# A change to a kernel

A Trainium2 kernel in Tile. Each change is traced through the code before it is run; then its result is given, and at the end why.

## The inputs

From the reference program:

~~~python
D_MODEL = 1024
BATCH = 1
SEQ = 256
DEPTH = 2
N_MIXERS = 2
MOBA_HEADS = 16
MOBA_HEAD_DIM = D_MODEL // MOBA_HEADS
MOBA_BLOCK = 256
MOBA_TOPK = 3
MOBA_QCHUNK = 128
GMLP_EXPAND = 6
GMLP_DV = GMLP_EXPAND * D_MODEL // 2
GMLP_GROUPS = 8
GMLP_GROUP_DIM = GMLP_DV // GMLP_GROUPS
GMLP_CHUNK = 128
MOE_GROUPS = 8
MOE_EXPERTS_PER_GROUP = 8
MOE_EXPERTS = MOE_GROUPS * MOE_EXPERTS_PER_GROUP
MOE_TOPK = 2
MOE_D_EXPERT = D_MODEL // 4
MOE_ROW_BLOCK = 128
LN_EPS = 1e-5
DEEPNORM_ALPHA = (2.0 * DEPTH) ** 0.25
DEEPNORM_BETA = (8.0 * DEPTH) ** -0.25
N_MOBA_LAYERS = (DEPTH + 1) // 2
N_GMLP_LAYERS = DEPTH // 2
kernel_name = "hybrid_moba_gmlp_hmoe_deepnorm"
_drawn_inputs = setup_inputs
def setup_inputs(seed: int = 0) -> dict:
    key = jax.random.key(seed)
    ks = jax.random.split(key, 24)
    D, E, F = D_MODEL, MOE_EXPERTS, MOE_D_EXPERT
    nrm = lambda k, shape, s: jax.random.normal(k, shape, jnp.float32) * s
    return {
        "x": nrm(ks[0], (BATCH, SEQ, D), 1.0),
        "moba_w_qkv": nrm(ks[1], (N_MOBA_LAYERS, D, 3 * D), D ** -0.5),
        "moba_w_o": nrm(ks[2], (N_MOBA_LAYERS, D, D), D ** -0.5 * DEEPNORM_BETA),
        "gmlp_w_in": nrm(ks[3], (N_GMLP_LAYERS, D, 2 * GMLP_DV), D ** -0.5),
        "gmlp_b_in": nrm(ks[4], (N_GMLP_LAYERS, 2 * GMLP_DV), 0.02),
        "gmlp_ln_g": 1.0 + nrm(ks[5], (N_GMLP_LAYERS, GMLP_DV), 0.02),
        "gmlp_ln_b": nrm(ks[6], (N_GMLP_LAYERS, GMLP_DV), 0.02),
        "gmlp_w_s": nrm(ks[7], (N_GMLP_LAYERS, GMLP_GROUPS, GMLP_CHUNK, GMLP_CHUNK), GMLP_CHUNK ** -0.5),
        "gmlp_b_s": 1.0 + nrm(ks[8], (N_GMLP_LAYERS, GMLP_GROUPS, GMLP_CHUNK), 0.02),
        "gmlp_w_out": nrm(ks[9], (N_GMLP_LAYERS, GMLP_DV, D), GMLP_DV ** -0.5 * DEEPNORM_BETA),
        "ln1_g": 1.0 + nrm(ks[10], (DEPTH, D), 0.02),
        "ln1_b": nrm(ks[11], (DEPTH, D), 0.02),
        "ln2_g": 1.0 + nrm(ks[12], (DEPTH, D), 0.02),
        "ln2_b": nrm(ks[13], (DEPTH, D), 0.02),
        "moe_w_grp": nrm(ks[14], (DEPTH, D, MOE_GROUPS), D ** -0.5),
        "moe_b_grp": nrm(ks[15], (DEPTH, MOE_GROUPS), 0.01),
        "moe_w_rt": nrm(ks[16], (DEPTH, D, E), D ** -0.5),
        "moe_b_rt": nrm(ks[17], (DEPTH, E), 0.01),
        "moe_w1": nrm(ks[18], (DEPTH, E, D, F), D ** -0.5),
        "moe_w3": nrm(ks[19], (DEPTH, E, D, F), D ** -0.5),
        "moe_w2": nrm(ks[20], (DEPTH, E, F, D), F ** -0.5 * DEEPNORM_BETA),
    }
def setup_inputs(seed=0):
    import zlib
    import numpy as np
    out = dict(_drawn_inputs(seed))
    spreads = {}
    factors = {'gmlp_b_in': 7.782,
     'gmlp_ln_g': 38.866,
     'gmlp_ln_b': 37.2,
     'gmlp_b_s': 28.008,
     'moe_b_grp': 27.353,
     'moe_b_rt': 23.525}
    for name, (base, spread) in spreads.items():
        noise = np.random.default_rng([zlib.crc32(name.encode()), seed]).standard_normal(out[name].shape)
        drawn = base * np.exp(spread * noise) if base else spread * noise
        out[name] = __import__('jax').numpy.asarray(drawn.astype(out[name].dtype))
    for name, factor in factors.items():
        out[name] = (out[name] * factor).astype(out[name].dtype)
    return out
~~~

## The kernel

This version passes the check below.

~~~python
from collections import deque
from contextlib import ExitStack
import concourse.bass as bass
import concourse.tile as tile
from concourse import mybir
from concourse._compat import with_exitstack
from concourse.masks import make_identity
F32 = mybir.dt.float32
BF16 = mybir.dt.bfloat16
I32 = mybir.dt.int32
U32 = mybir.dt.uint32
AF = mybir.ActivationFunctionType
OP = mybir.AluOpType
AX = mybir.AxisListType
PSUM = bass.MemoryType.PSUM
SP = mybir.EngineType.SP
P = 128
D = 1024
T = 256
NT = T // P
KC = D // P
DEPTH = 2
HEADS = 16
DV = 3072
NCH = DV // P
GG = 8
NE = 64
EG = 8
CAP = 32
ND = 1
NMAIN = NE - ND
NB = -(-NMAIN // 4)
NTAIL = 4
NBT = NB + NTAIL
STAT = 8
STARTS = [4 * b for b in range(NB)] + [NMAIN + 4 * b for b in range(NTAIL)]
EPS = 1e-5
ALPHA = (2.0 * DEPTH) ** 0.25
SCALE = 64.0 ** -0.5
NEG = -3.0e38
RING = 23
LATE = 4
FAR = 16384
@with_exitstack
def trunk(ctx: ExitStack, tc: tile.TileContext, t, out):
    nc = tc.nc
    const = ctx.enter_context(tc.tile_pool(name="const", bufs=1))
    small = ctx.enter_context(tc.tile_pool(name="small", bufs=2))
    ring = ctx.enter_context(tc.tile_pool(name="ring", bufs=1))
    psA = ctx.enter_context(tc.tile_pool(name="psA", bufs=2, space=PSUM))
    psB = ctx.enter_context(tc.tile_pool(name="psB", bufs=2, space=PSUM))
    psY = ctx.enter_context(tc.tile_pool(name="psY", bufs=4, space=PSUM))
    def bank(pool, tag):
        return pool.tile([P, 512], F32, tag=tag, name=tag)
    idle = deque(range(RING))
    held = {}
    def slot(late=False):
        i = idle.pop() if late else idle.popleft()
        s = ring.tile([P, 2048], F32, tag=f"s{i}", name=f"s{i}")
        held[id(s)] = (i, s)
        return s
    def drop(*slots):
        for s in slots:
            idle.append(held.pop(id(s))[0])
    def piece(src):
        w = slot()
        nc.sync.dma_start(w, src)
        return w
    def by_k(w):
        return w.rearrange("p (k f) -> p k f", k=KC)
    def by_k4(w):
        return w.rearrange("p (k f) -> p k f", k=4)
    def by_c(w):
        return w.rearrange("p (c n) -> p c n", c=2)
    def by_a(w):
        return w.rearrange("p (a d) -> p a d", a=NT)
    def row_bc(src, n):
        return bass.AP(tensor=src.tensor, offset=src.offset, ap=[[0, P], [1, n]])
    flip = [0]
    def copy(o, i):
        flip[0] ^= 1
        if flip[0]:
            nc.vector.tensor_copy(o, i)
        else:
            nc.scalar.copy(o, i)
    xT_slot = slot()
    xT = by_k(xT_slot)
    wq = slot()
    for i in range(4):
        nc.sync.dma_start(xT[:, 2 * i:2 * i + 2, :], t["xT"][:, 2 * i:2 * i + 2, :])
        nc.sync.dma_start(wq[:, i * 512:(i + 1) * 512], t["wqkv"][0][:, i * 512:(i + 1) * 512])
    qkv_w = [wq] + [piece(t["wqkv"][i]) for i in range(1, 3)]
    x = by_a(slot())
    ident = const.tile([P, P], F32, name="ident")
    make_identity(nc, ident)
    alpha = const.tile([P, P], F32, name="alpha")
    nc.vector.tensor_scalar(alpha, ident, ALPHA, None, op0=OP.mult)
    maskc = const.tile([P, 384], F32, name="maskc")
    nc.gpsimd.memset(maskc, 0.0)
    for c0 in (0, 256):
        nc.gpsimd.affine_select(out=maskc[:, c0:c0 + P], in_=maskc[:, c0:c0 + P], compare_op=OP.is_ge,
                                fill=NEG, base=0, pattern=[[-1, P]], channel_multiplier=1)
    triu_b = const.tile([P, P], BF16, name="triu_b")
    nc.gpsimd.memset(triu_b, 1.0)
    nc.gpsimd.affine_select(out=triu_b, in_=triu_b, compare_op=OP.is_gt, fill=0.0, base=0,
                            pattern=[[1, P]], channel_multiplier=-1)
    ones = const.tile([P, P], F32, name="ones")
    nc.gpsimd.memset(ones, 1.0)
    ones_b = const.tile([P, P], BF16, name="ones_b")
    nc.gpsimd.memset(ones_b, 1.0)
    mhalf = const.tile([P, 1], F32, name="mhalf")
    nc.gpsimd.memset(mhalf, -0.5)
    def iota(out, pattern, base, mult):
        nc.gpsimd.iota(out, pattern=pattern, base=base, channel_multiplier=mult,
                       allow_small_or_imprecise_dtypes=True)
    def ramp(shape, pattern, base, mult, name):
        it = const.tile(shape, F32, name=name)
        iota(it, pattern, base, mult)
        return it
    iota_t = ramp([P, T], [[1, T]], 0, 0, "iota_t")
    iota_s = ramp([P, CAP * STAT], [[1, CAP * STAT]], FAR, 0, "iota_s")
    erow = const.tile([P, NE], F32, name="erow")
    nc.gpsimd.memset(erow, 0.0)
    iota(erow[:, ND:ND + STAT], [[CAP, STAT]], FAR, 0)
    eneg = const.tile([P, NE], F32, name="eneg")
    nc.gpsimd.memset(eneg, 0.0)
    nc.gpsimd.memset(eneg[:, ND:ND + STAT], -1.0e6)
    rev8 = ramp([P, EG], [[-1, EG]], EG, 0, "rev8")
    nib = const.tile([P, NBT], F32, name="nib")
    iota(nib[:, :NB], [[-P, NB]], 0, 0)
    iota(nib[:, NB:], [[-P, NTAIL]], -CAP * NMAIN, 0)
    tokid = ramp([P, NT], [[P, NT]], 0, 1, "tokid")
    eidx = ramp([NE, 1], [[0, 1]], 0, 1, "eidx")
    thr = ramp([NE, 8], [[CAP, 8]], 0, 0, "thr")
    iota80 = ramp([NE, 4 * NBT], [[1, 4 * NBT]], 0, 0, "iota80")
    dense = const.tile([NE, 1], F32, name="dense")
    nc.vector.tensor_scalar(dense, eidx, float(ND), 1.0e4, op0=OP.is_lt, op1=OP.mult)
    stat = const.tile([NE, 1], F32, name="stat")
    nc.vector.tensor_scalar(stat, eidx, float(ND), None, op0=OP.is_ge)
    nc.vector.scalar_tensor_tensor(stat, eidx, float(ND + STAT), stat, op0=OP.is_lt, op1=OP.mult)
    statd = const.tile([NE, 1], F32, name="statd")
    nc.vector.tensor_add(statd, stat, dense)
    nc.vector.tensor_scalar(thr, thr, dense, None, op0=OP.add)
    def load_ln(g, b, l):
        gb = slot()
        nc.sync.dma_start(gb[:, :D], row_bc(t[g][l], D))
        nc.sync.dma_start(gb[:, D:], row_bc(t[b][l], D))
        return gb
    def rsqrt(var):
        ve = small.tile([P, 1], F32, tag="ve", name="ve")
        nc.vector.tensor_scalar(ve, var, EPS, None, op0=OP.add)
        r = small.tile([P, 1], F32, tag="rs", name="rs")
        nc.gpsimd.tensor_tensor(r, ve, mhalf, op=OP.pow)
        return r
    def stats(src, st):
        for h in range(2):
            nc.vector.bn_stats(st[:, h, :], src[h])
    def norm(x, a, s, st, gb, then):
        mv = small.tile([P, 2], F32, tag="mv", name="mv")
        nc.vector.bn_aggr(mv, st)
        rstd = rsqrt(mv[:, 1:2])
        for h in range(2):
            sl = slice(h * 512, (h + 1) * 512)
            y = x[:, a, sl]
            nc.vector.scalar_tensor_tensor(y, s[h], mv[:, 0:1], gb[:, sl], op0=OP.subtract, op1=OP.mult)
            nc.vector.scalar_tensor_tensor(y, y, rstd, gb[:, D + h * 512:D + (h + 1) * 512], op0=OP.mult, op1=OP.add)
            then(a, h)
    def close(x, a, acc, gb, then):
        s = [x[:, a, h * 512:(h + 1) * 512] for h in range(2)]
        for h in range(2):
            nc.vector.scalar_tensor_tensor(s[h], s[h], ALPHA, acc[a][h], op0=OP.mult, op1=OP.add)
        st = small.tile([P, 2, 6], F32, tag="bns", name="bns")
        stats(s, st)
        norm(x, a, s, st, gb, then)
    def transposer(x):
        got = []
        def half(a, h):
            if not got:
                got.append(slot(True))
            xT = by_k(got[0])
            ps = bank(psB, "B")
            for k in range(4):
                kc = 4 * h + k
                nc.tensor.transpose(ps[:, k * P:(k + 1) * P], x[:, a, kc * P:(kc + 1) * P], ident)
            nc.scalar.copy(xT[:, 4 * h:4 * h + 4, a * P:(a + 1) * P], ps.rearrange("p (k t) -> p k t", k=4))
        return got, half
    def attention(xT_slot, x):
        xT = by_k(xT_slot)
        with tc.tile_pool(name="att2", bufs=2) as att2:
            o_slot = slot()
            oT = by_k(o_slot)
            ys = [slot() for _ in range(2)]
            def qkv(g, w):
                y = ys[g % 2]
                qT = y[:, 0:1024].rearrange("p (c j t) -> p c j t", c=2, j=2)
                kT = y[:, 1024:1536].rearrange("p (c t) -> p c t", c=2)
                v = y[:, 1536:2048].rearrange("p (a f) -> p a f", a=NT)
                nc.gpsimd.memset(qT[64:, :, 0, :], 0.0)
                nc.gpsimd.memset(qT[:64, :, 1, :], 0.0)
                for i in range(2):
                    wt = by_k(w[i])
                    for c in range(2):
                        ps = bank(psA, "A")
                        for kc in range(KC):
                            nc.tensor.matmul(ps[:, :T], wt[:, kc, c * P:(c + 1) * P], xT[:, kc, :],
                                             start=(kc == 0), stop=(kc == KC - 1))
                        if i == 0:
                            nc.scalar.mul(qT[:64, c, 0, :], ps[:64, :T], SCALE)
                            nc.scalar.mul(qT[64:, c, 1, :], ps[64:, :T], SCALE)
                        else:
                            nc.vector.tensor_copy(kT[:, c, :], ps[:, :T])
                    drop(w[i])
                wt = by_k(w[2])
                for a in range(NT):
                    ps = bank(psA, "A")
                    for kc in range(KC):
                        nc.tensor.matmul(ps[:, :256], xT[:, kc, a * P:(a + 1) * P], wt[:, kc, :],
                                         start=(kc == 0), stop=(kc == KC - 1))
                    nc.scalar.copy(v[:, a, :], ps[:, :256])
                drop(w[2])
                return qT, kT, v
            def heads(g, c, qT, kT, v, pool, tag):
                ss = [bank(psB, "B") for _ in range(2)]
                for j in range(2):
                    for q, n, o in ((0, P, 0), (1, T, P)):
                        nc.tensor.matmul(ss[j][:, o:o + n], qT[:, c, j, q * P:(q + 1) * P], kT[:, c, :n],
                                         start=True, stop=True)
                pts = []
                for j in range(2):
                    p = att2.tile([P, 384], F32, tag="p", name="p")
                    m = att2.tile([P, 2], F32, tag="m", name="m")
                    nc.vector.tensor_add(p, ss[j][:, :384], maskc)
                    nc.vector.tensor_reduce(m[:, 0:1], p[:, :P], axis=AX.X, op=OP.max, negate=True)
                    nc.vector.tensor_reduce(m[:, 1:2], p[:, P:], axis=AX.X, op=OP.max, negate=True)
                    l = att2.tile([P, 2], F32, tag="l", name="l")
                    nc.scalar.activation(p[:, :P], p[:, :P], AF.Exp, bias=m[:, 0:1], accum_out=l[:, 0:1])
                    nc.scalar.activation(p[:, P:], p[:, P:], AF.Exp, bias=m[:, 1:2], accum_out=l[:, 1:2])
                    nc.vector.reciprocal(l, l)
                    nc.vector.tensor_scalar(p[:, :P], p[:, :P], l[:, 0:1], None, op0=OP.mult)
                    nc.vector.tensor_scalar(p[:, P:], p[:, P:], l[:, 1:2], None, op0=OP.mult)
                    pp = bank(pool, tag)
                    for i in range(3):
                        nc.tensor.transpose(pp[:, i * P:(i + 1) * P], p[:, i * P:(i + 1) * P], ident)
                    pt = att2.tile([P, 384], F32, tag="pt", name="pt")
                    nc.scalar.copy(pt, pp[:, :384])
                    pts.append(pt)
                po = bank(pool, tag)
                for n0, a in ((0, 0), (P, 1)):
                    for j in range(2):
                        f = 128 * c + 64 * j
                        rhs = pts[j][:, :T] if a == 0 else pts[j][:, T:]
                        nc.tensor.matmul(po[64 * j:64 * j + 64, n0:T], v[:, a, f:f + 64], rhs,
                                         start=(a == 0), stop=(a == 1))
                nc.vector.tensor_copy(oT[:, 2 * g + c, :], po[:, :T])
            w = qkv_w
            for g in range(3):
                qkv_g = qkv(g, w)
                if g == 0:
                    nc.sync.dma_start(x, t["x"].rearrange("(a p) d -> p a d", p=P))
                w = [piece(t["wqkv"][3 * (g + 1) + i]) for i in range(3)]
                for c in range(2):
                    heads(g, c, *qkv_g, psY, "Y")
            qkv_g = qkv(3, w)
            drop(xT_slot)
            wo = [piece(t["wo"][i]) for i in range(4)]
            gb = load_ln("ln1_g", "ln1_b", 0)
            yT, half = transposer(x)
            acc = [[bank(psY, "Y") for _ in range(2)] for _ in range(NT)]
            def proj(a, cs):
                for c in cs:
                    for h in range(2):
                        nc.tensor.matmul(acc[a][h], oT[:, c, a * P:(a + 1) * P],
                                         by_c(wo[c // 2])[:, c % 2, h * 512:(h + 1) * 512],
                                         start=(c == 0), stop=(c == KC - 1))
            for c in range(2):
                heads(3, c, *qkv_g, psA, "A")
            drop(*ys)
            for i in range(2):
                for a in range(NT):
                    proj(a, (2 * i, 2 * i + 1))
                drop(wo[i])
            proj(0, range(4, 8))
            proj(1, range(4, 7))
            close(x, 0, acc, gb, half)
            proj(1, (7,))
            drop(wo[2], wo[3], o_slot)
            close(x, 1, acc, gb, half)
            drop(gb)
            return yT[0]
    def gmlp(xT_slot, x):
        xT = by_k(xT_slot)
        with tc.tile_pool(name="gm", bufs=1) as gm, tc.tile_pool(name="gm2", bufs=2) as gm2:
            cols = gm.tile([P, 3, NCH], F32, name="cols")
            nc.scalar.dma_start(cols, t["gcols"])
            wb_slot = slot()
            wb = wb_slot.rearrange("p (i g q) -> p i g q", i=2, g=GG)
            ws, bs = wb[:, 0], wb[:, 1]
            nc.scalar.dma_start(ws, t["gw_s"])
            nc.scalar.dma_start(bs, row_bc(t["gb_s"], GG * P).rearrange("p (g q) -> p g q", g=GG))
            nc.gpsimd.affine_select(out=ws, in_=ws, compare_op=OP.is_ge, fill=0.0, base=0,
                                    pattern=[[0, GG], [1, P]], channel_multiplier=-1)
            rs = gm.tile([P, GG, P], F32, name="rs")
            v_slots, vt = [], []
            def new_v():
                v_slots.append(slot(len(vt) > 0))
                vt.append(by_a(v_slots[-1]))
            new_v()
            st = gm.tile([P, NT, 6, 6], F32, name="vst")
            def v_mm(ps, w, a, ks):
                for kc in ks:
                    nc.tensor.matmul(ps, xT[:, kc, a * P:(a + 1) * P], by_k4(w[kc // 4])[:, kc % 4, :],
                                     start=(kc == 0), stop=(kc == KC - 1))
            def v_out(cb, a, ps, bv):
                v = vt[cb // 2][:, a, (cb % 2) * 512:(cb % 2) * 512 + 512]
                nc.vector.tensor_add(v, ps, bv)
                nc.scalar.activation(v, v, AF.Gelu)
                nc.vector.bn_stats(st[:, a, cb, :], v)
            def v_load(cb):
                w = [piece(t["wv"][2 * cb + i]) for i in range(2)]
                bv = gm2.tile([P, 512], F32, tag="bv", name="bv")
                nc.scalar.dma_start(bv, row_bc(t["gb_v"][cb * 512:(cb + 1) * 512], 512))
                return w, bv
            ld = [v_load(cb) for cb in range(2)]
            for a in range(NT):
                for cb in range(2):
                    ps = bank(psA, "A") if cb == 0 else bank(psB, "B")
                    v_mm(ps, ld[cb][0], a, range(KC))
                    v_out(cb, a, ps, ld[cb][1])
            drop(*ld[0][0], *ld[1][0])
            for h in range(2):
                ps = bank(psA, "A")
                nc.tensor.matmul(ps, ones, ws[:, 4 * h:4 * h + 4, :], start=True, stop=True)
                nc.scalar.copy(rs[:, 4 * h:4 * h + 4, :], ps.rearrange("p (g q) -> p g q", g=4))
            for cb in range(2, 6):
                if cb % 2 == 0:
                    new_v()
                w, bv = v_load(cb)
                ps = [bank(psA, "A"), bank(psB, "B")]
                for i in range(2):
                    for a in range(NT):
                        v_mm(ps[a], w, a, range(4 * i, 4 * i + 4))
                    drop(w[i])
                for a in range(NT):
                    v_out(cb, a, ps[a], bv)
            nrm = []
            for a in range(NT):
                mv = small.tile([P, 2], F32, tag="mv", name="mv")
                nc.vector.bn_aggr(mv, st[:, a])
                nrm.append((mv, rsqrt(mv[:, 1:2])))
            for cb in range(6):
                for a in range(NT):
                    v = vt[cb // 2][:, a, (cb % 2) * 512:(cb % 2) * 512 + 512]
                    nc.vector.tensor_scalar(v, v, nrm[a][0][:, 0:1], nrm[a][1], op0=OP.subtract, op1=OP.mult)
            acc = [[bank(psY, "Y") for _ in range(2)] for _ in range(NT)]
            def proj(a, i, mx, wo):
                for h in range(2):
                    nc.tensor.matmul(acc[a][h], mx[:, a, :], by_c(wo)[:, i % 2, h * 512:(h + 1) * 512],
                                     start=(i == 0), stop=(i == NCH - 1))
            late = []
            for i2 in range(NCH // 2):
                w = piece(t["wu"][i2])
                wo = piece(t["wout"][i2])
                for j in range(2):
                    i = 2 * i2 + j
                    g = i // 3
                    pu = bank(psA, "A")
                    for kc in range(KC):
                        nc.tensor.matmul(pu[:, :T], by_k(w)[:, kc, j * P:(j + 1) * P], xT[:, kc, :],
                                         start=(kc == 0), stop=(kc == KC - 1))
                    u = gm2.tile([P, T], F32, tag="u", name="u")
                    nc.scalar.activation(u, pu[:, :T], AF.Gelu, bias=cols[:, 0, i:i + 1])
                    cc = gm2.tile([P, P], F32, tag="cc", name="cc")
                    nc.vector.scalar_tensor_tensor(cc, rs[:, g, :], cols[:, 2, i:i + 1], bs[:, g, :],
                                                   op0=OP.mult, op1=OP.add)
                    pm = bank(psB, "B")
                    for a in range(NT):
                        nc.tensor.matmul(pm[:, a * P:(a + 1) * P], vt[i // 8][:, a, (i % 8) * P:(i % 8 + 1) * P],
                                         ws[:, g, :], start=True, stop=True)
                    mx = gm2.tile([P, NT, P], F32, tag="mx", name="mx", bufs=LATE + 1)
                    nc.vector.scalar_tensor_tensor(mx, pm[:, :T].rearrange("p (a q) -> p a q", a=NT),
                                                   cols[:, 1, i:i + 1],
                                                   cc[:, None, :].to_broadcast([P, NT, P]),
                                                   op0=OP.mult, op1=OP.add)
                    nc.vector.tensor_mul(mx, mx, u.rearrange("p (a q) -> p a q", a=NT))
                    if i < NCH - LATE:
                        for a in range(NT):
                            proj(a, i, mx, wo)
                    else:
                        late.append((i, mx, wo))
                    if i % 8 == 7:
                        drop(v_slots[i // 8])
                drop(w)
                if 2 * i2 + 1 < NCH - LATE:
                    drop(wo)
            drop(xT_slot, wb_slot)
            gb = load_ln("ln1_g", "ln1_b", 1)
            yT, half = transposer(x)
            for l in late:
                proj(0, *l)
            for l in late[:-1]:
                proj(1, *l)
            close(x, 0, acc, gb, half)
            proj(1, *late[-1])
            drop(*(l[2] for l in late[1::2]))
            close(x, 1, acc, gb, half)
            drop(gb)
            return yT[0]
    def moe(l, xT_slot, x, then):
        xT = by_k(xT_slot)
        with tc.tile_pool(name="mr", bufs=1) as mr:
            wr = mr.tile([P, KC, 72], F32, name="wr")
            nc.scalar.dma_start(wr, t["wr"][l])
            br = mr.tile([P, 72], F32, name="br")
            nc.scalar.dma_start(br, row_bc(t["br"][l], 72))
            lg = mr.tile([P, NT, 72], F32, name="lg")
            ps = bank(psB, "B")
            for a in range(NT):
                for kc in range(KC):
                    nc.tensor.matmul(ps[:, 72 * a:72 * a + 72], xT[:, kc, a * P:(a + 1) * P], wr[:, kc, :],
                                     start=(kc == 0), stop=(kc == KC - 1))
            nc.vector.tensor_tensor(lg, ps[:, :2 * 72].rearrange("p (a e) -> p a e", a=NT),
                                    br[:, None, :].to_broadcast([P, NT, 72]), op=OP.add)
            def bc(v, n):
                return v[:, :, None].to_broadcast([P, NT, n])
            def over(c, n):
                return c[:, None, :].to_broadcast([P, NT, n])
            def new(n, name, dt=F32):
                return mr.tile([P, NT, n], dt, name=name)
            def dense_up(e):
                w = [piece(t["w13"][l, half, e]) for half in range(2)]
                pa = [bank(psA, "A") for _ in range(NT)]
                for half in range(2):
                    for k in range(4):
                        kc = 4 * half + k
                        for a in range(NT):
                            nc.tensor.matmul(pa[a], xT[:, kc, a * P:(a + 1) * P], by_k4(w[half])[:, k, :],
                                             start=(kc == 0), stop=(kc == KC - 1))
                drop(*w)
                h = new(256, f"dh{e % 2}")
                for a in range(NT):
                    nc.scalar.activation(h[:, a, :], pa[a][:, :256], AF.Silu)
                    nc.vector.tensor_mul(h[:, a, :], h[:, a, :], pa[a][:, 256:])
                return h
            def dense_down(e, h, gate, acc, w2):
                pt = bank(psA, "A")
                for a in range(NT):
                    nc.vector.tensor_scalar(h[:, a, :], h[:, a, :], gate[:, a:a + 1], None, op0=OP.mult)
                    for c in range(2):
                        nc.tensor.transpose(pt[:, (2 * c + a) * P:(2 * c + a + 1) * P],
                                            h[:, a, c * P:(c + 1) * P], ident)
                hT = mr.tile([P, 2, T], F32, tag="dT", name="dT")
                nc.scalar.copy(hT, pt.rearrange("p (c s) -> p c s", c=2))
                for a in range(NT):
                    for n in range(2):
                        for c in range(2):
                            nc.tensor.matmul(acc[a][n], hT[:, c, a * P:(a + 1) * P], by_c(w2)[:, c, n * 512:(n + 1) * 512],
                                             start=(e == 0 and c == 0), stop=False)
                drop(w2)
            gl, el = lg[:, :, :EG], lg[:, :, EG:]
            r = mr.tile([P, 10, NT], F32, name="r")
            gm, se, ig, e2, g1, g2, s1, s2, t1, t2 = (r[:, i, :] for i in range(10))
            def first_max(vals, m, rev, idx, n, name):
                tmp = new(n, name + "t")
                oh = new(n, name)
                nc.vector.tensor_tensor(tmp, vals, bc(m, n), op=OP.is_equal)
                nc.vector.tensor_mul(tmp, tmp, over(rev, n))
                nc.vector.tensor_reduce(idx, tmp, axis=AX.X, op=OP.max)
                nc.vector.tensor_tensor(oh, over(rev, n), bc(idx, n), op=OP.is_equal)
                return oh
            nc.vector.tensor_reduce(gm, gl, axis=AX.X, op=OP.max)
            og = first_max(gl, gm, rev8, ig, EG, "og")
            pen = new(EG, "pen")
            nc.vector.tensor_scalar(pen, og, -1.0, -NEG, op0=OP.add, op1=OP.mult)
            em = new(NE, "em")
            for a in range(NT):
                nc.vector.tensor_tensor(em[:, a, :].rearrange("p (g e) -> p g e", g=EG),
                                        el[:, a, :].rearrange("p (g e) -> p g e", g=EG),
                                        pen[:, a, :, None].to_broadcast([P, EG, EG]), op=OP.add)
            top, at = new(8, "top"), new(8, "at", U32)
            for a in range(NT):
                nc.vector.max(out=top[:, a, :], in_=em[:, a, :])
                nc.vector.max_index(out=at[:, a, :], in_max=top[:, a, :], in_values=em[:, a, :])
            m1, m2 = top[:, :, 0], top[:, :, 1]
            who = new(2, "who")
            nc.vector.tensor_copy(who, at[:, :, 0:2])
            o1, o2 = new(NE, "o1"), new(NE, "o2")
            for i, o in enumerate((o1, o2)):
                nc.vector.tensor_tensor(o, over(iota_t[:, :NE], NE), bc(who[:, :, i], NE), op=OP.is_equal)
            ab = new(NE, "ab", BF16)
            nc.vector.tensor_add(ab, o1, o2)
            prb = bank(psB, "B")
            pr = prb[:, :2 * NE].rearrange("p (a e) -> p a e", a=NT)
            nc.tensor.matmul(pr[:, 0, :], triu_b, ab[:, 0, :], start=True, stop=True)
            nc.tensor.matmul(pr[:, 1, :], ones_b, ab[:, 0, :], start=True, stop=False)
            nc.tensor.matmul(pr[:, 1, :], triu_b, ab[:, 1, :], start=False, stop=True)
            pc = bank(psB, "B")
            for a in range(NT):
                nc.tensor.matmul(pc[:NE, 0:1], ab[:, a, :], ones_b[:, 0:1], start=(a == 0), stop=(a == NT - 1))
            def places(sl, outs, name):
                for i, (oh, s) in enumerate(zip((o1, o2), outs)):
                    tmp = new(NE, f"{name}{i}")
                    nc.vector.tensor_mul(tmp, oh, sl)
                    nc.vector.tensor_reduce(s, tmp, axis=AX.X, op=OP.add)
            sl = new(NE, "sl")
            nc.vector.scalar_tensor_tensor(sl, pr, float(CAP), over(erow, NE), op0=OP.is_lt, op1=OP.mult)
            nc.vector.tensor_tensor(sl, sl, pr, op=OP.add)
            places(sl, (t1, t2), "ps")
            def one_hots(b, m):
                oh = [m[:, 256 * i:256 * i + 256].rearrange("p (a s) -> p a s", a=NT) for i in range(3)]
                n = CAP * (NMAIN - STARTS[b]) if b == NB - 1 else P
                for i in range(2):
                    if n < P:
                        nc.vector.memset(oh[i][:, :, n:], 0.0)
                    if 4 * b < STAT:
                        at, s = iota_s[:, P * b:P * b + P], (t1, t2)[i][:, :, None]
                    else:
                        at, s = iota_t[:, :n], sm[i][:, :, b:b + 1]
                    nc.vector.tensor_tensor(oh[i][:, :, :n], over(at, n), s.to_broadcast([P, NT, n]), op=OP.is_equal)
                nc.any.tensor_tensor(oh[2], oh[0], oh[1], op=OP.add)
                return oh
            def gather(b, m=None, y=None):
                m = slot(b < 2) if m is None else m
                y = slot(b < 2) if y is None else y
                oh = one_hots(b, m)
                xg = y[:, :D].rearrange("p (k s) -> p k s", k=KC)
                for k4 in range(2):
                    ps = bank(psB, "B")
                    for k in range(4):
                        kc = 4 * k4 + k
                        for a in range(NT):
                            nc.tensor.matmul(ps[:, k * P:(k + 1) * P], x[:, a, kc * P:(kc + 1) * P], oh[2][:, a, :],
                                             start=(a == 0), stop=(a == NT - 1))
                    copy(xg[:, 4 * k4:4 * k4 + 4, :], ps.rearrange("p (k s) -> p k s", k=4))
                return m, y, oh, xg
            def scatter(m, y, oh, xg):
                pi = bank(psB, "B")
                for i, v in ((0, v1), (1, v2)):
                    for a in range(NT):
                        nc.tensor.matmul(pi[:, 0:2], oh[i][:, a, :], v[:, a, :],
                                         start=(i == 0 and a == 0), stop=(i == 1 and a == NT - 1))
                info = small.tile([P, 2], F32, tag="info", name="info")
                nc.vector.tensor_copy(info, pi[:, 0:2])
                gT = m[:, 768:1024]
                nc.vector.tensor_scalar(gT, iota_t, info[:, 0:1], info[:, 1:2], op0=OP.is_equal, op1=OP.mult)
                return (m, y), xg, gT, m[:, 1024:1280], m[:, 1280:1536].rearrange("p (c s) -> p c s", c=2), y[:, D:]
            first = gather(0)
            dh = [dense_up(e) for e in range(ND)]
            dw2 = [piece(t["w2"][l, e]) for e in range(ND)]
            drop(xT_slot)
            dg = new(EG, "dg")
            nc.vector.tensor_tensor(dg, gl, bc(gm, EG), op=OP.subtract)
            nc.scalar.activation(dg, dg, AF.Exp)
            nc.vector.tensor_reduce(se, dg, axis=AX.X, op=OP.add)
            nc.vector.tensor_sub(e2, m2, m1)
            nc.scalar.activation(e2, e2, AF.Exp)
            nc.vector.scalar_tensor_tensor(g1, e2, 1.0, se, op0=OP.add, op1=OP.mult)
            nc.vector.reciprocal(g1, g1)
            nc.vector.tensor_mul(g2, e2, g1)
            v1, v2 = new(2, "v1"), new(2, "v2")
            for v, g in ((v1, g1), (v2, g2)):
                nc.vector.tensor_copy(v[:, :, 0], tokid)
                nc.vector.tensor_copy(v[:, :, 1], g)
            dgate = new(ND, "dgate")
            dg2 = new(ND, "dg2")
            nc.vector.tensor_tensor(dgate, o1[:, :, :ND], bc(g1, ND), op=OP.mult)
            nc.vector.tensor_tensor(dg2, o2[:, :, :ND], bc(g2, ND), op=OP.mult)
            nc.vector.tensor_add(dgate, dgate, dg2)
            first = scatter(*first)
            rank = new(NE, "rank")
            nc.scalar.copy(rank, pr)
            sd = new(NE, "sd")
            nc.vector.scalar_tensor_tensor(sd, rank, float(CAP), over(eneg, NE), op0=OP.is_lt, op1=OP.mult)
            nc.vector.tensor_add(sd, sd, rank)
            q = mr.tile([NE, 8], F32, name="q")
            cnt, ex, base, end, p1, nk = (q[:, i:i + 1] for i in range(6))
            nc.vector.tensor_copy(cnt, pc[:NE, 0:1])
            gt = mr.tile([NE, 8], F32, name="gt")
            nc.vector.tensor_scalar(gt, thr, cnt, None, op0=OP.is_lt)
            nc.vector.tensor_reduce(nk, gt, axis=AX.X, op=OP.add)
            nc.vector.tensor_scalar(ex, nk, stat, stat, op0=OP.max, op1=OP.subtract)
            exb = mr.tile([NE, 1], BF16, name="exb")
            nc.vector.tensor_copy(exb, ex)
            pb = bank(psB, "B")
            nc.tensor.matmul(pb[:NE, 0:1], triu_b[:NE, :NE], exb, start=True, stop=True)
            nc.vector.tensor_scalar(base, pb[:NE, 0:1], float(STAT), None, op0=OP.add)
            nc.vector.tensor_add(end, base, ex)
            mb = mr.tile([NE, 4 * NBT], F32, name="mb")
            nc.vector.tensor_scalar(mb, iota80, base, None, op0=OP.is_ge)
            nc.vector.scalar_tensor_tensor(mb, iota80, end, mb, op0=OP.is_lt, op1=OP.mult)
            pl = bank(psB, "B")
            nc.tensor.matmul(pl[0:1, 0:4 * NBT], eidx, mb, start=True, stop=True)
            nc.tensor.matmul(pl[0:1, 4 * NBT:4 * NBT + 1], exb, ones_b[:NE, 0:1], start=True, stop=True,
                             skip_group_check=True)
            li = mr.tile([1, 4 * NBT + 1], I32, name="li")
            nc.vector.tensor_copy(li, pl[0:1, 0:4 * NBT + 1])
            nc.vector.tensor_scalar(p1, base, statd, float(CAP), op0=OP.subtract, op1=OP.mult)
            dd = mr.tile([NE, NE], F32, name="dd")
            nc.vector.tensor_scalar(dd, ident[:NE, :NE], p1, None, op0=OP.mult)
            pd = bank(psB, "B")
            nc.tensor.matmul(pd[:, :NE], ones[:NE, :], dd, start=True, stop=True)
            nc.vector.tensor_tensor(sd, sd, over(pd[:, :NE], NE), op=OP.add)
            places(sd, (s1, s2), "pd")
            sm = []
            for i, s in enumerate((s1, s2)):
                m = new(NBT, f"sm{i}")
                nc.vector.tensor_tensor(m, over(nib, NBT), bc(s, NBT), op=OP.add)
                sm.append(m)
            def load(src, regs, into=None):
                ws = [slot() for _ in regs] if into is None else into
                for w, e in zip(ws, regs):
                    nc.sync.dma_start(w, src[bass.ds(e, 1)])
                return ws
            def block_regs(b):
                n = NMAIN - STARTS[b] if b == NB - 1 else 4
                s0 = STARTS[b]
                if s0 + n <= STAT:
                    return [ND + s0 + j for j in range(n)]
                return [nc.values_load(li[0:1, s0 + j:s0 + j + 1], engines=(SP,), min_val=0, max_val=NE - 1)
                        for j in range(n)]
            def up(xg, h, load_half, release=True):
                pa = bank(psA, "A")
                for half in range(2):
                    w = load_half(half)
                    for k in range(4):
                        kc = 4 * half + k
                        for j in range(4):
                            nc.tensor.matmul(pa[32 * j:32 * j + 32, :], xg[:, kc, 32 * j:32 * j + 32],
                                             by_k4(w[min(j, len(w) - 1)])[:, k, :],
                                             start=(kc == 0), stop=(kc == KC - 1))
                    if release:
                        drop(*w)
                nc.scalar.activation(h, pa[:, :256], AF.Silu)
                nc.vector.tensor_mul(h, h, pa[:, 256:])
            def down(h, hT, ye, w, gT, last=False, extra=False):
                pt = bank(psA, "A")
                for c in range(2):
                    nc.tensor.transpose(pt[:, c * P:(c + 1) * P], h[:, c * P:(c + 1) * P], ident)
                nc.vector.tensor_copy(hT, pt[:, :256].rearrange("p (c s) -> p c s", c=2))
                for n in range(2):
                    py = bank(psB, "B")
                    for c in range(2):
                        for j in range(4):
                            nc.tensor.matmul(py[32 * j:32 * j + 32, :], hT[:, c, 32 * j:32 * j + 32],
                                             by_c(w[min(j, len(w) - 1)])[:, c, n * 512:(n + 1) * 512],
                                             start=(c == 0), stop=(c == 1))
                    copy(ye[:, n * 512:(n + 1) * 512], py)
                    if last:
                        back(n, gT, ye, last, extra)
                if not last:
                    for n in range(2):
                        back(n, gT, ye, last, extra)
            def back(n, gT, ye, last, extra):
                for a in range(NT):
                    nc.tensor.matmul(acc[a][n], gT[:, a * P:(a + 1) * P], ye[:, n * 512:(n + 1) * 512],
                                     start=False, stop=last, skip_group_check=extra)
            acc = [[bank(psY, "Y") for _ in range(2)] for _ in range(NT)]
            nxt = first
            for b in range(NB - 1):
                mine, xg, gT, h, hT, ye = nxt
                regs = block_regs(b)
                up(xg, h, lambda half: load(t["w13"][l, half], regs))
                w2 = load(t["w2"][l], regs)
                if b == NB // 2:
                    for a in range(NT):
                        for n in range(2):
                            nc.tensor.matmul(acc[a][n], alpha, x[:, a, n * 512:(n + 1) * 512], start=False, stop=False)
                nxt = scatter(*gather(b + 1))
                if b == 0:
                    for e in range(ND):
                        dense_down(e, dh[e], dgate[:, :, e], acc, dw2[e])
                down(h, hT, ye, w2, gT)
                drop(*w2, *mine)
            mine, xg, gT, h, hT, ye = nxt
            regs = block_regs(NB - 1)
            up(xg, h, lambda half: load(t["w13"][l, half], regs))
            w2 = [slot() for _ in regs]
            for n in range(2):
                for w, e in zip(w2, regs):
                    nc.sync.dma_start(by_c(w)[:, :, n * 512:(n + 1) * 512],
                                      t["w2"][l, bass.ds(e, 1)].rearrange("e p (c n) -> (e p) c n", c=2)
                                      [:, :, n * 512:(n + 1) * 512])
            gb = load_ln("ln2_g", "ln2_b", l)
            down(h, hT, ye, w2, gT, last=True)
            drop(*w2, *mine)
            st = [mr.tile([P, 2, 6], F32, name=f"st{a}") for a in range(NT)]
            for a in range(NT):
                stats(acc[a], st[a])
            own = [slot() for _ in range(6)]
            more = nc.values_load(li[0:1, 4 * NBT:4 * NBT + 1], min_val=0, max_val=4 * NBT)
            def tail(b):
                if b == NBT:
                    return
                with tc.If(more > STARTS[b] - STAT):
                    _, xg, gT, h, hT, ye = scatter(*gather(b, own[0], own[1]))
                    regs = block_regs(b)
                    up(xg, h, lambda half: load(t["w13"][l, half], regs, own[2:]), False)
                    down(h, hT, ye, load(t["w2"][l], regs, own[2:]), gT, extra=True)
                    tail(b + 1)
                    if b == NB:
                        for a in range(NT):
                            stats(acc[a], st[a])
            tail(NB)
            drop(*own)
            for a in range(NT):
                norm(x, a, acc[a], st[a], gb, then)
            drop(gb)
    def store(a, h):
        sl = slice(h * 512, (h + 1) * 512)
        nc.sync.dma_start(out[a * P:(a + 1) * P, sl], x[:, a, sl])
    xT = attention(xT_slot, x)
    yT, half = transposer(x)
    moe(0, xT, x, half)
    xT = gmlp(yT[0], x)
    moe(1, xT, x, store)
def _laid_out(i):
    import numpy as np
    def c(a):
        return np.ascontiguousarray(a)
    x = np.asarray(i["x"])[0]
    wqkv = np.asarray(i["moba_w_qkv"])[0]
    wo = np.asarray(i["moba_w_o"])[0]
    win = np.asarray(i["gmlp_w_in"])[0]
    wout = np.asarray(i["gmlp_w_out"])[0]
    bin_ = np.asarray(i["gmlp_b_in"])[0]
    w1, w3, w2 = (np.asarray(i[k]) for k in ("moe_w1", "moe_w3", "moe_w2"))
    o = {
        "x": c(x),
        "xT": c(x.T.reshape(KC, P, T).transpose(1, 0, 2)),
        "wqkv": c(wqkv.reshape(KC, P, 3, 4, 256).transpose(3, 2, 1, 0, 4)).reshape(12, P, 2048),
        "wo": c(wo.reshape(4, 2, P, D).transpose(0, 2, 1, 3)).reshape(4, P, 2048),
        "wu": c(win[:, :DV].reshape(KC, P, 12, 256).transpose(2, 1, 0, 3)).reshape(12, P, 2048),
        "wv": c(win[:, DV:].reshape(2, 4, P, 6, 512).transpose(3, 0, 2, 1, 4)).reshape(12, P, 2048),
        "wout": c(wout.reshape(12, 2, P, D).transpose(0, 2, 1, 3)).reshape(12, P, 2048),
        "gb_v": c(bin_[DV:]),
        "gcols": c(np.stack([bin_[:DV].reshape(NCH, P).T, np.asarray(i["gmlp_ln_g"])[0].reshape(NCH, P).T,
                             np.asarray(i["gmlp_ln_b"])[0].reshape(NCH, P).T], axis=1)),
        "gb_s": c(np.asarray(i["gmlp_b_s"])[0].reshape(GG * P)),
        "gw_s": c(np.asarray(i["gmlp_w_s"])[0].transpose(2, 0, 1)),
        "wr": c(np.concatenate([np.asarray(i["moe_w_grp"]), np.asarray(i["moe_w_rt"])], axis=2)
                .reshape(DEPTH, KC, P, 72).transpose(0, 2, 1, 3)),
        "br": c(np.concatenate([np.asarray(i["moe_b_grp"]), np.asarray(i["moe_b_rt"])], axis=1)),
        "w13": c(np.stack([w1.reshape(DEPTH, NE, 2, 4, P, 256), w3.reshape(DEPTH, NE, 2, 4, P, 256)], axis=5)
                 .transpose(0, 2, 1, 4, 3, 5, 6)).reshape(DEPTH, 2, NE, P, 2048),
        "w2": c(w2.reshape(DEPTH, NE, 2, P, D).transpose(0, 1, 3, 2, 4)).reshape(DEPTH, NE, P, 2048),
    }
    for k in ("ln1_g", "ln1_b", "ln2_g", "ln2_b"):
        o[k] = c(np.asarray(i[k]))
    return o
def kernel(**inputs):
    import concourse.bacc as bacc
    from concourse.bass_utils import run_bass_kernel_spmd
    arrays = _laid_out(inputs)
    nc = bacc.Bacc("TRN2", target_bir_lowering=False, num_devices=1)
    t = {k: nc.dram_tensor(f"in_{k}", a.shape, mybir.dt.from_np(a.dtype), kind="ExternalInput").ap()
         for k, a in arrays.items()}
    out = nc.dram_tensor("out_0", (T, D), F32, kind="ExternalOutput").ap()
    with tile.TileContext(nc) as tc:
        trunk(tc, t, out)
    r = run_bass_kernel_spmd(nc, [{f"in_{k}": a for k, a in arrays.items()}], core_ids=[0])
    return r.results[0]["out_0"].reshape(1, T, D)
~~~

## The check

Each version is built for the chip and then run in the instruction-level simulator with its race detector on. The run must end, and the outputs must be finite and agree with the reference within bounds. A version can fail by a data race, a semaphore race, a deadlock, NaN or inf, wrong values, a read of memory that it has not written, or a refusal by the build. The simulator fills memory that was never written with NaN and refuses most reads of bytes that still belong to an earlier tile. Tile gives a tile its slot at its first write; tiles of one tag take their slots in the order in which the code first writes them, while other ready work may be reordered; a deadlock over slots is found when the kernel is built.

## Change 1, to the kernel above

~~~diff
--- before.py
+++ after.py
@@ -665,7 +665,7 @@
                         for n in range(2):
                             nc.tensor.matmul(acc[a][n], alpha, x[:, a, n * 512:(n + 1) * 512], start=False, stop=False)
                 nxt = scatter(*gather(b + 1))
-                if b == 0:
+                if b == 3:
                     for e in range(ND):
                         dense_down(e, dh[e], dgate[:, :, e], acc, dw2[e])
                 down(h, hT, ye, w2, gT)
~~~

### Trace

1. The diff has one hunk, in `moe`. `if b == 0:` becomes `if b == 3:`, so the `dense_down` call moves from trip 0 to trip 3. It touches the four psY banks `acc[a][n]` (tag "Y"), one psA bank `pt`, the tile `dT`, the ring slot `dw2[0]`, `dh0` and `dgate`. No shape or index changes.

2. Constants: `ND = 1`, `NMAIN = 63`, `NB = 16`, and the loop runs `b` from 0 to 14. Trip 3 is reached, so the call still happens once per layer. The alpha matmuls run at `b == NB // 2`, which is 8 and comes after 3, so their order against the call is unchanged.

3. Can the longer hold on `dw2[0]` exhaust the ring? `slot` takes from `idle`, which begins with 23 entries. In a middle trip the live slots are `x` (1), `mine` (2), the next pair (2), `dw2` (1), at most four weight slots for a half or for `w2`, and in layer 0 none yet for the transposer. That is near ten of 23. The queue cannot run dry, and the piece was loaded long before, so no slot cycle appears.

4. Are `dh[0]` and `dgate` still intact at trip 3? `dh0`, `dgate` and `dT` come from `mr` with `bufs=1`, each under its own tag, and nothing in trips 0 to 2 writes them. `dense_down` writes `pt` with transposes before `nc.scalar.copy(hT, ...)`. This closes: the inputs survive.

5. Who starts the accumulation in `acc`? Three writers are printed before the tail. `dense_down` has `start=(e == 0 and c == 0)`. `back` has `start=False, stop=last`. The alpha matmul has `start=False, stop=False`. So the only start for each of the four banks is in `dense_down`, at `c == 0`.

6. Trip 0 before the change: `dense_down` ran ahead of `down(h, hT, ye, w2, gT)`, so the start preceded every `back`. After the change: trip 0 goes straight to `down`, whose `back(n, ...)` issues `nc.tensor.matmul(acc[a][n], gT..., start=False, ...)` for n = 0, 1 and a = 0, 1. These are the first writes of the fresh `acc` tiles.

7. What does a matmul without a start meet there? The PSUM page of the Trainium skill states that it adds where the written bit is set and overwrites where it is clear, and that a group lacking its first flag accumulates onto whatever an earlier matmul left. In layer 0 the psY slots last belonged to attention: `pp`/`po` in `heads` and then the four `acc` banks filled by `proj` over 512 columns and 128 partitions. Those matmuls set the bits, and `close` read with VectorE, which clears none. The four new tiles take the same four slots. So trip 0 adds to the attention projection's bytes, which belong to an earlier tile, and nothing in the `acc` tiles has been written before that.

8. Does the group bookkeeping agree? The tail calls `back` with `extra=True`, which passes `skip_group_check`, because its group was already stopped by `last=True`. In trip 0 `extra` is False, so the check is active, while attention's groups were stopped at `c == KC - 1` and no new one is open. Which message an active check gives is not printed.

9. Suppose execution continues through trips 1 and 2, adding to the same sums. At trip 3 the `c == 0` matmul of `dense_down` has a start. The PSUM page says it clears the bits of the whole bank and overwrites. All 512 columns and 128 partitions are covered, so the sums of blocks 0, 1 and 2 vanish: slots 0 to 7 hold experts 1 to 8, and slots 8 to 11 follow. Trips 3 to 15 and the alpha term stay. The stale data is erased too, so the result would be finite yet lack many routed contributions, far beyond rounding.

10. Could ordering rescue it? All these writers are TensorE matmuls on the same tiles, and Tile keeps their dependent order. The start cannot move ahead of trip 0's `back`.

11. Ranking: both faults are certain. The unstarted accumulation over another tile's bytes comes first, in trip 0 of layer 0; the loss of three blocks follows at trip 3. The forecast is a stop at the unstarted accumulation, with wrong values as the nearest alternative should that addition go unrefused.

Verdict before the run: it reads memory that it has not written, or goes out of bounds (chance of passing: 2 in 100).

### Result

The version read memory that it had not written, or went out of bounds.

~~~text
RuntimeError: Attempt to read data for psum tensor Y_1087 (id: 84) accessed memory that's potentially conflicting with
  - Y_711 (line 54, id: 55)
~~~

## Trying a fix

Steps 5 to 7 found it: `Y_1087` (id 84) is an `acc` tile first touched by `back` with `start=False`, over bytes of the earlier psY tile `Y_711` (line 54, id 55). The start must move to trip 0's `back` and leave `dense_down`, which otherwise causes step 9's loss.

~~~diff
--- before.py
+++ after.py
@@ -455,5 +455,5 @@
                         for c in range(2):
                             nc.tensor.matmul(acc[a][n], hT[:, c, a * P:(a + 1) * P], by_c(w2)[:, c, n * 512:(n + 1) * 512],
-                                             start=(e == 0 and c == 0), stop=False)
+                                             start=False, stop=False)
                 drop(w2)
             gl, el = lg[:, :, :EG], lg[:, :, EG:]
@@ -632,5 +632,5 @@
                 nc.scalar.activation(h, pa[:, :256], AF.Silu)
                 nc.vector.tensor_mul(h, h, pa[:, 256:])
-            def down(h, hT, ye, w, gT, last=False, extra=False):
+            def down(h, hT, ye, w, gT, last=False, extra=False, first=False):
                 pt = bank(psA, "A")
                 for c in range(2):
@@ -649,9 +649,9 @@
                 if not last:
                     for n in range(2):
-                        back(n, gT, ye, last, extra)
-            def back(n, gT, ye, last, extra):
+                        back(n, gT, ye, last, extra, first)
+            def back(n, gT, ye, last, extra, first=False):
                 for a in range(NT):
                     nc.tensor.matmul(acc[a][n], gT[:, a * P:(a + 1) * P], ye[:, n * 512:(n + 1) * 512],
-                                     start=False, stop=last, skip_group_check=extra)
+                                     start=first, stop=last, skip_group_check=extra)
             acc = [[bank(psY, "Y") for _ in range(2)] for _ in range(NT)]
             nxt = first
@@ -669,5 +669,5 @@
                     for e in range(ND):
                         dense_down(e, dh[e], dgate[:, :, e], acc, dw2[e])
-                down(h, hT, ye, w2, gT)
+                down(h, hT, ye, w2, gT, first=(b == 0))
                 drop(*w2, *mine)
             mine, xg, gT, h, hT, ye = nxt
~~~

In trip 0 `back` writes each of the four banks once, over all 128 partitions and 512 columns, so one start apiece covers every byte. `dense_down` in trip 3 and the alpha matmuls in trip 8 then add. The sum keeps all its terms, only in another order. `dw2[0]` stays held three trips longer, well inside 23 slots. The remaining risk is a slot wait caused by the changed ring rotation. Chance of passing: 93 in 100.

The patched version passed the check.

The run confirms that the unstarted accumulation is gone and that the outputs stay within bounds; the patched version was not run on a chip. The patch cures the fault: trip 0 opens the four banks and no later matmul clears them. `dense_down` stays at trip 3, and no overlap or part of the change is given up. The hunks were run together, so none is proven alone. No other printed place needs mending.

## Why change 1 failed

The rule is that the first matmul into each `acc` bank must carry the `start`, and no later one of that group may carry another. It comes from the message, which shows that this matmul without a start reads its destination, and from the PSUM page of the Trainium skill. In the passing kernel, `dense_down` at `b == 0` ran before `down`, and this protected the `start=False` in `back`.

A chip would be harmed (not run): by the PSUM page, trip 0 adds to stale data where the written bit is set, and the start at trip 3 then clears the bits and overwrites, losing blocks 0, 1 and 2.

The trace in hindsight. The forecast was right. Steps 5 to 7 decided it, and the rule of step 9 gives the second fault. Step 9 has one slip: "Trips 3 to 15" counts a trip 15, but block 15 comes after the loop, whose trips end at 14. That second fault never showed in a run, because the first stopped the failing version, and it is absent from the patched version, where `dense_down` has `start=False`. Step 8's doubt is partly settled: the reported refusal is the read, and no group message appears. Step 7 took attention as the earlier owner; the message does not name it.

To carry over. When a change moves one contributor to a shared PSUM accumulation, find which matmul carries `start` and check that it is still the group's first matmul in each bank and 32-partition quadrant, and that no later matmul carries one there while matmuls of the group are still to come. By the PSUM page, a region that VectorE first sets to zero, with no `start` on any of its matmuls, is also sound on a trn2 chip; that says nothing of the simulator's group check.
